# A change to a kernel

A Trainium2 kernel in Tile. Each change is traced through the code before it is run; then its result is given, and at the end why.

## The inputs

From the reference program:

~~~python
D_MODEL = 2048
BATCH = 1
SEQ = 512
DEPTH = 2
DIFF_HEADS = 8
DIFF_QK_DIM = 64
DIFF_V_DIM = 128
DIFF_WIDTH = DIFF_HEADS * DIFF_V_DIM
MLA_HEADS = 8
MLA_Q_RANK = 512
MLA_KV_RANK = 512
MLA_NOPE_DIM = 128
MLA_ROPE_DIM = 64
MLA_V_DIM = 128
MLA_WIDTH = MLA_HEADS * MLA_V_DIM
MIX_WIDTH = DIFF_WIDTH + MLA_WIDTH
IN_SIZES = (
    DIFF_HEADS * 2 * DIFF_QK_DIM,
    DIFF_HEADS * 2 * DIFF_QK_DIM,
    DIFF_WIDTH,
    DIFF_WIDTH,
    MLA_Q_RANK,
    MLA_KV_RANK,
    MLA_ROPE_DIM,
    MLA_WIDTH,
)
IN_WIDTH = sum(IN_SIZES)
ROPE_THETA = 10000.0
NUM_BUCKETS = 32
MAX_DISTANCE = 128
BLOCK_Q = 128
EPS = 1e-6
NEG_INF = -1e30
kernel_name = "hymba_diffattn_mla_hybrid"
_drawn_inputs = setup_inputs
def setup_inputs(seed: int = 0) -> dict:
    key = jax.random.key(seed)
    ks = jax.random.split(key, 12)
    f32 = jnp.float32
    x = jax.random.normal(ks[0], (BATCH, SEQ, D_MODEL), f32)
    norm_g = 1.0 + 0.02 * jax.random.normal(ks[1], (DEPTH, D_MODEL), f32)
    w_in = jax.random.normal(ks[2], (DEPTH, D_MODEL, IN_WIDTH), f32) * D_MODEL ** -0.5
    diff_lambda = 0.1 * jax.random.normal(ks[3], (DEPTH, 4, DIFF_QK_DIM), f32)
    diff_subln_g = 1.0 + 0.02 * jax.random.normal(ks[4], (DEPTH, DIFF_V_DIM), f32)
    rel_bias_table = 0.2 * jax.random.normal(ks[5], (NUM_BUCKETS, DIFF_HEADS), f32)
    mla_q_norm_g = 1.0 + 0.02 * jax.random.normal(ks[6], (DEPTH, MLA_Q_RANK), f32)
    w_uq = jax.random.normal(ks[7], (DEPTH, MLA_Q_RANK, MLA_HEADS * (MLA_NOPE_DIM + MLA_ROPE_DIM)), f32) * MLA_Q_RANK ** -0.5
    mla_kv_norm_g = 1.0 + 0.02 * jax.random.normal(ks[8], (DEPTH, MLA_KV_RANK), f32)
    w_ukv = jax.random.normal(ks[9], (DEPTH, MLA_KV_RANK, MLA_HEADS * (MLA_NOPE_DIM + MLA_V_DIM)), f32) * MLA_KV_RANK ** -0.5
    w_out = jax.random.normal(ks[10], (DEPTH, MIX_WIDTH, D_MODEL), f32) * MIX_WIDTH ** -0.5
    final_norm_g = 1.0 + 0.02 * jax.random.normal(ks[11], (D_MODEL,), f32)
    return {"x": x, "norm_g": norm_g, "w_in": w_in, "diff_lambda": diff_lambda,
            "diff_subln_g": diff_subln_g, "rel_bias_table": rel_bias_table,
            "mla_q_norm_g": mla_q_norm_g, "w_uq": w_uq, "mla_kv_norm_g": mla_kv_norm_g,
            "w_ukv": w_ukv, "w_out": w_out, "final_norm_g": final_norm_g}
def setup_inputs(seed=0):
    import zlib
    import numpy as np
    out = dict(_drawn_inputs(seed))
    spreads = {}
    factors = {'norm_g': 3.019,
     'diff_lambda': 3.331,
     'diff_subln_g': 6.796,
     'mla_q_norm_g': 8.0,
     'mla_kv_norm_g': 8.0,
     'final_norm_g': 2.905}
    for name, (base, spread) in spreads.items():
        noise = np.random.default_rng([zlib.crc32(name.encode()), seed]).standard_normal(out[name].shape)
        drawn = base * np.exp(spread * noise) if base else spread * noise
        out[name] = __import__('jax').numpy.asarray(drawn.astype(out[name].dtype))
    for name, factor in factors.items():
        out[name] = (out[name] * factor).astype(out[name].dtype)
    return out
~~~

## The kernel

This version passes the check below.

~~~python
import math
from contextlib import ExitStack
import concourse.bass as bass
import concourse.tile as tile
from concourse import mybir
from concourse.masks import make_identity
from concourse._compat import with_exitstack
F32 = mybir.dt.float32
F32R = mybir.dt.float32r
AF = mybir.ActivationFunctionType
ALU = mybir.AluOpType
AX = mybir.AxisListType
P = 128
T = 512
D = 2048
KC = D // P
DEPTH = 2
EW = 6208
C_Q, C_K, C_V, C_Z = 0, 1024, 2048, 3072
C_CQ, C_CKV, C_KR, C_ZB = 4096, 4608, 5120, 5184
EPS = 1e-6
NH = 8
MLA_SCALE = 192.0 ** -0.5
MLA_AT = {"S": (2.5, 3.5, 5.5, 7.5), "T": (5, 7, 9.5, 11), "A": (0.5, 1, 1.5, 2)}
DIFF_AT = {"S": (3, 4, 7, 10), "T": (6, 9, 13, 15), "A": (0.5, 1, 1.5, 2), "F": 5}
LAST_AT = {"S": (3, 4, 7, 10), "T": (6, 9, 13, 15), "A": (16.5, 17, 17.5, 18), "F": 20}
MIX_AT = 6
def after(at, n):
    return {k: tuple(v + n for v in vs) if k == "A" else vs + n if k == "F" else vs for k, vs in at.items()}
class WStream:
    def __init__(self, nc, pool, dma_ahead=2, split_ahead=1):
        self.nc, self.pool = nc, pool
        self.descs, self.raw, self.parts = [], {}, {}
        self.nd = self.ns = self.i = 0
        self.da, self.sa = dma_ahead, split_ahead
    def _dma(self, i):
        views, width, _ = self.descs[i]
        r = self.pool.tile([P, 1024], F32, tag="raw", name=f"raw{i}", bufs=2)
        for dst, src in views:
            self.nc.sync.dma_start(out=dst(r), in_=src)
        self.raw[i] = r
    def _split(self, i):
        nc = self.nc
        _, width, kind = self.descs[i]
        r = self.raw.pop(i)
        a = self.pool.tile([P, 1024], F32R, tag="whi", name=f"whi{i}", bufs=2)
        b = self.pool.tile([P, 1024], F32R, tag="wlo", name=f"wlo{i}", bufs=2)
        if kind == "kr":
            for t, k0 in ((a, 0), (b, 8)):
                tv = t.rearrange("p (k s c) -> p k s c", s=2, c=64)
                rv = r.rearrange("p (k c) -> p k c", c=64)[:, k0:k0 + 8, :]
                nc.scalar.copy(out=tv[:, :, 0, :], in_=rv)
                nc.vector.tensor_tensor(out=tv[:, :, 1, :], in0=rv, in1=tv[:, :, 0, :].bitcast(F32), op=ALU.subtract)
        else:
            nc.scalar.copy(out=a[:, :width], in_=r[:, :width])
            nc.vector.tensor_tensor(out=b[:, :width], in0=r[:, :width], in1=a[:, :width].bitcast(F32), op=ALU.subtract)
        self.parts[i] = (a, b)
    def ahead(self):
        while self.nd < min(self.i + self.da, len(self.descs)):
            self._dma(self.nd)
            self.nd += 1
        while self.ns < min(self.i + self.sa, len(self.descs)):
            self._split(self.ns)
            self.ns += 1
    def get(self, ahead=True):
        i = self.i
        self.i += 1
        if ahead:
            self.ahead()
        return self.parts.pop(i)
def run_jobs(ws, jobs, steps):
    steps = sorted(steps, key=lambda s: s[0])
    done = s = 0
    for n, gen in jobs:
        for _ in gen():
            done += 1
            n -= 1
            while s < len(steps) and steps[s][0] <= done:
                steps[s][1]()
                s += 1
        assert n == 0
    for _, f in steps[s:]:
        f()
@with_exitstack
def trunk(ctx, tc, x, norm_g, w_in, diff_lambda, diff_subln_g, rel_bias_table, mla_q_norm_g,
          w_uq, mla_kv_norm_g, w_ukv, w_out, final_norm_g, onehot, tables, out):
    nc = tc.nc
    x2 = x[0]
    out2 = out[0]
    sb = ctx.enter_context(tc.tile_pool(name="sb", bufs=1))
    psum = ctx.enter_context(tc.tile_pool(name="psum", bufs=1, space=bass.MemoryType.PSUM))
    dram = ctx.enter_context(tc.tile_pool(name="dram", bufs=1, space=bass.MemoryType.DRAM))
    ctx.enter_context(tc.manual_schedule(engines={mybir.EngineType.PE}))
    nc.scalar.preload_act_table_set("natural_log_exp_and_others")
    uid = [0]
    def t_(shape, dt, tag, bufs):
        uid[0] += 1
        return sb.tile(shape, dt, tag=tag, name=f"{tag}_{uid[0]}", bufs=bufs)
    def p_(tag, bufs):
        uid[0] += 1
        return psum.tile([P, T], F32, tag=tag, name=f"p{tag}_{uid[0]}", bufs=bufs)
    def tmp():
        return t_([P, T], F32, "tmp", 4)
    def f32(ap):
        return ap.bitcast(F32)
    ws = WStream(nc, sb)
    def b_half(src2d, c0, r0):
        def dst(r):
            return r.rearrange("p (k c) -> p k c", c=P)
        return ([(dst, src2d[r0:r0 + 1024, c0:c0 + P].rearrange("(k p) c -> p k c", p=P))], 1024, "std")
    def b_kouter(src2d, c0, j):
        def dst(r):
            return r.rearrange("p (k c) -> p k c", c=T)
        return ([(dst, src2d[j * 256:(j + 1) * 256, c0:c0 + T].rearrange("(k p) c -> p k c", p=P))], 1024, "std")
    def b_kr(src2d):
        def dst(r):
            return r.rearrange("p (k c) -> p k c", c=64)
        return ([(dst, src2d[:, C_KR:C_KR + 64].rearrange("(k p) c -> p k c", p=P))], 1024, "kr")
    def uq_view(src2d, c0, n):
        return src2d[:, c0:c0 + n].rearrange("(k p) c -> p k c", p=P)
    def b_uq(src2d, j):
        def part(o, n):
            return lambda r: r.rearrange("p (k c) -> p k c", c=256)[:, :, o:o + n]
        return ([(part(0, 192), uq_view(src2d, j * 384, 192)), (part(192, 64), uq_view(src2d, j * 384 + 320, 64))], 1024, "std")
    def b_uk(kv2d, h, uq2d=None):
        def dst(o):
            return lambda r: r[:, o:o + 512].rearrange("p (k c) -> p k c", c=P)
        views = [(dst(0), uq_view(kv2d, h * 256, P))]
        if uq2d is not None:
            views.append((dst(512), uq_view(uq2d, h * 192, P)))
        return (views, 512 * len(views), "std")
    def b_uv(src2d, q, j):
        views = []
        for k in range(2):
            def dst(r, k=k):
                return r[:, k * T:(k + 1) * T].rearrange("p (h c) -> p h c", c=P)
            row = (2 * j + k) * P
            views.append((dst, src2d[row:row + P, q * 1024:(q + 1) * 1024].rearrange("p (h c) -> p h c", c=256)[:, :, P:]))
        return (views, 1024, "std")
    ident = sb.tile([P, P], F32, name="ident")
    make_identity(nc, ident)
    ones = sb.tile([P, P], F32R, name="ones")
    ones_f = sb.tile([P, P], F32, name="ones_f")
    nc.vector.memset(ones_f, 1.0)
    nc.vector.tensor_copy(out=ones, in_=ones_f)
    eps = sb.tile([P, 1], F32, name="eps")
    nc.vector.memset(eps, EPS)
    NG = 32 + 16 + 8 + 8 + 2
    graw = t_([NG, P], F32, "graw", 1)
    nc.sync.dma_start(out=graw[0:32, :], in_=norm_g.rearrange("l (k p) -> (l k) p", p=P))
    nc.sync.dma_start(out=graw[32:48, :], in_=final_norm_g.rearrange("(k p) -> k p", p=P))
    nc.sync.dma_start(out=graw[48:56, :], in_=mla_q_norm_g.rearrange("l (k p) -> (l k) p", p=P))
    nc.sync.dma_start(out=graw[56:64, :], in_=mla_kv_norm_g.rearrange("l (k p) -> (l k) p", p=P))
    nc.sync.dma_start(out=graw[64:66, :], in_=diff_subln_g)
    xt = [None] * KC
    def fetch_x(k):
        xt[k] = t_([P, 4, P], F32, "mb", 8)
        nc.scalar.dma_start(out=xt[k], in_=x2[:, k * P:(k + 1) * P].rearrange("(t p) c -> p t c", p=P))
    for k in range(8):
        fetch_x(k)
    gps = p_("acc", 3)
    nc.tensor.transpose(out=gps[:, :NG], in_=graw, identity=ident[:NG, :NG])
    g = sb.tile([P, NG], F32, name="g")
    nc.vector.tensor_copy(out=g, in_=gps[:, :NG])
    def g_norm(l, k):
        return g[:, l * 16 + k:l * 16 + k + 1]
    def g_fin(k):
        return g[:, 32 + k:33 + k]
    def g_q(l, k):
        return g[:, 48 + l * 4 + k:49 + l * 4 + k]
    def g_kv(l, k):
        return g[:, 56 + l * 4 + k:57 + l * 4 + k]
    lam_init = [0.8 - 0.6 * math.exp(-0.3 * l) for l in range(DEPTH)]
    gsub = sb.tile([P, 2], F32, name="gsub")
    for l in range(DEPTH):
        nc.vector.tensor_scalar(out=gsub[:, l:l + 1], in0=g[:, 64 + l:65 + l], scalar1=1.0 - lam_init[l], scalar2=None, op0=ALU.mult)
    xres = dram.tile([DEPTH, KC, P, T], F32, name="xres")
    xh, xl = [None] * KC, [None] * KC
    def split_into(k, src, scale):
        hi = t_([P, T], F32R, f"xh{k}", 1)
        lo = t_([P, T], F32R, f"xl{k}", 1)
        if scale is None:
            nc.scalar.copy(out=hi, in_=src)
            nc.vector.tensor_tensor(out=lo, in0=src, in1=f32(hi), op=ALU.subtract)
        else:
            nc.scalar.activation(out=hi, in_=src, func=AF.Copy, scale=scale)
            nc.vector.scalar_tensor_tensor(out=lo, in0=src, scalar=scale, in1=f32(hi), op0=ALU.mult, op1=ALU.subtract)
        return hi, lo
    def load_x(k):
        ps = p_("tp", 2)
        for t in range(4):
            nc.tensor.transpose(out=ps[:, t * P:(t + 1) * P], in_=xt[k][:, t, :], identity=ident)
        if k + 8 < KC:
            fetch_x(k + 8)
        xr = t_([P, T], F32, "ma", 8)
        nc.vector.tensor_copy(out=xr, in_=ps)
        nc.gpsimd.dma_start(out=xres[0, k], in_=xr)
        xh[k], xl[k] = split_into(k, xr, g_norm(0, k))
        square_into(xr, k, KC - 1)
    def rsqrt_of(dst, src, n):
        shape = list(dst.shape)
        u, v = (tmp(), tmp()) if shape == [P, T] else [t_(shape, F32, f"rs{i}", 1) for i in range(2)]
        nc.scalar.activation(out=u, in_=src, func=AF.Identity, scale=1.0 / n, bias=eps[:, 0:1])
        nc.scalar.activation(out=dst, in_=u, func=AF.Ln)
        nc.scalar.activation(out=dst, in_=dst, func=AF.Exp, scale=-0.5)
        nc.scalar.activation(out=v, in_=dst, func=AF.Square)
        nc.vector.scalar_tensor_tensor(out=v, in0=u, scalar=-0.5, in1=v, op0=ALU.mult, op1=ALU.mult)
        nc.vector.scalar_tensor_tensor(out=dst, in0=v, scalar=1.5, in1=dst, op0=ALU.add, op1=ALU.mult)
    st = {}
    def square_into(src, i, last):
        sq = tmp() if i else t_([P, T], F32, "gate", 1)
        nc.scalar.activation(out=sq, in_=src, func=AF.Square)
        if i == 0:
            st["sq"] = sq
        else:
            nc.vector.tensor_tensor(out=st["sq"], in0=st["sq"], in1=sq, op=ALU.add)
        if i == last:
            st["sum"] = ones_sum(st["sq"])
    def ones_sum(acc):
        hi = t_([P, T], F32R, "kr", 2)
        lo = t_([P, T], F32R, "kr", 2)
        nc.scalar.copy(out=hi, in_=acc)
        nc.vector.tensor_tensor(out=lo, in0=acc, in1=f32(hi), op=ALU.subtract)
        def mm():
            ps = p_("acc", 3)
            nc.tensor.matmul(ps, ones, hi, start=True, stop=False)
            nc.tensor.matmul(ps, ones, lo, start=False, stop=True)
            return ps
        return mm
    def mm3(acc, wh, wl, rh, rl, first, last):
        nc.tensor.matmul(acc, wh, rh, start=first, stop=False)
        nc.tensor.matmul(acc, wh, rl, start=False, stop=False)
        nc.tensor.matmul(acc, wl, rh, start=False, stop=last)
    def job_proj(src2d, c0, evac, halves=(0, 1)):
        ws.descs += [b_half(src2d, c0, half * 1024) for half in halves]
        def gen():
            acc = p_("acc", 3)
            for i, half in enumerate(halves):
                hi, lo = ws.get()
                for k in range(8):
                    kc = half * 8 + k
                    c = slice(k * P, (k + 1) * P)
                    end = i == 1 and k == 7
                    mm3(acc, hi[:, c], lo[:, c], xh[kc], xl[kc], i == 0 and k == 0, end)
                    if end:
                        evac(acc)
                    if k % 2:
                        yield
        return 8, gen
    def job_kouter(src2d, c0, evac, xload):
        ws.descs += [b_kouter(src2d, c0, j) for j in range(8)]
        def gen():
            accs = [p_("acc", 3), p_("acc", 3), p_("s", 2), p_("s", 2)]
            xload(0)
            xload(1)
            for j in range(8):
                hi, lo = ws.get()
                for kk in range(2):
                    kc = 2 * j + kk
                    if kc + 2 < KC:
                        xload(kc + 2)
                    for i in range(4):
                        c = slice(kk * T + i * P, kk * T + (i + 1) * P)
                        mm3(accs[i], hi[:, c], lo[:, c], xh[kc], xl[kc], kc == 0, kc == KC - 1)
                        if kc == KC - 1:
                            evac(i)(accs[i])
                    yield
        return 16, gen
    def job_kr(src2d, evac):
        ws.descs.append(b_kr(src2d))
        def gen():
            acc = p_("acc", 3)
            ab = ws.get()
            for kc in range(KC):
                w = ab[kc // 8][:, (kc % 8) * P:(kc % 8 + 1) * P]
                nc.tensor.matmul(acc, w, xh[kc], start=kc == 0, stop=False)
                nc.tensor.matmul(acc, w, xl[kc], start=False, stop=kc == KC - 1)
                if kc == KC - 1:
                    evac(acc)
                if kc % 4 == 3:
                    yield
        return 4, gen
    def job_uq(src2d, j, cin):
        ws.descs.append(b_uq(src2d, j))
        def gen():
            hi, lo = ws.get()
            for o, evac in ((P, evac_qr), (0, evac_qn)):
                acc = p_("acc", 3)
                for kc in range(4):
                    c = cin[kc]
                    w = slice(kc * 256 + o, kc * 256 + o + P)
                    mm3(acc, hi[:, w], lo[:, w], c[:, 0, :], c[:, 1, :], kc == 0, kc == 3)
                    if kc == 3:
                        evac(acc)
                    if kc % 2:
                        yield
        return 4, gen
    def job_uk(kv2d, h, ckv, uq2d=None, cq=None):
        ws.descs.append(b_uk(kv2d, h, uq2d))
        def gen():
            hi, lo = ws.get()
            for o, evac, cin in ((0, evac_kn, ckv), (512, evac_qn, cq))[:1 if uq2d is None else 2]:
                acc = p_("acc", 3)
                for kc in range(4):
                    c = cin[kc]
                    w = slice(o + kc * P, o + (kc + 1) * P)
                    mm3(acc, hi[:, w], lo[:, w], c[:, 0, :], c[:, 1, :], kc == 0, kc == 3)
                    if kc == 3:
                        evac(acc)
                    if kc % 2:
                        yield
        return 2 if uq2d is None else 4, gen
    def job_v(blocks, parts, scaled_by):
        ws.descs += blocks
        n = 2 * len(blocks)
        def gen():
            accs = [p_("acc", 3), p_("acc", 3), p_("acc", 3), p_("o", 1)]
            v = t_([P, 2, 4 * T], F32R, "v", 1)
            for j in range(len(blocks)):
                hi, lo = ws.get()
                for kk in range(2):
                    kc = 2 * j + kk
                    xhi, xlo = parts(kc)
                    w = slice(kk * T, (kk + 1) * T)
                    for t in range(4):
                        c = slice(t * P, (t + 1) * P)
                        nc.tensor.matmul(accs[t], xhi[:, c], hi[:, w], start=kc == 0, stop=False)
                        nc.tensor.matmul(accs[t], xhi[:, c], lo[:, w], start=False, stop=False)
                        nc.tensor.matmul(accs[t], xlo[:, c], hi[:, w], start=False, stop=kc == n - 1)
                        if kc == n - 1:
                            vh, vl = v[:, 0, t * T:(t + 1) * T], v[:, 1, t * T:(t + 1) * T]
                            if scaled_by is None:
                                nc.scalar.copy(out=vh, in_=accs[t])
                                nc.vector.tensor_tensor(out=vl, in0=accs[t], in1=f32(vh), op=ALU.subtract)
                            else:
                                r = rstd[1][:, t:t + 1]
                                nc.scalar.activation(out=vh, in_=accs[t], func=AF.Copy, scale=r)
                                nc.vector.scalar_tensor_tensor(out=vl, in0=accs[t], scalar=r, in1=f32(vh), op0=ALU.mult, op1=ALU.subtract)
                        if t % 2:
                            yield
            st["v"] = v
        return 2 * n, gen
    def job_out_half(l, d, accs, ms):
        ws.descs.append(b_half(w_out[l], d * P, 1024))
        def gen():
            accs[d] = p_("acc", 3)
            hi, lo = ws.get()
            for k in range(8):
                c = slice(k * P, (k + 1) * P)
                mm3(accs[d], hi[:, c], lo[:, c], *ms[k], k == 0, False)
                if k % 2:
                    yield
        return 4, gen
    def job_out_rest(l, d, accs, ms, evac):
        ws.descs.append(b_half(w_out[l], d * P, 0))
        def gen():
            hi, lo = ws.get()
            for k in range(8):
                c = slice(k * P, (k + 1) * P)
                mm3(accs[d], hi[:, c], lo[:, c], *ms[8 + k], False, k == 7)
                if k == 7:
                    evac(accs[d])
                if k % 2:
                    yield
        return 4, gen
    def job_out_pair(l, accs, ms, evac):
        ws.descs += [b_half(w_out[l], d * P, 0) for d in range(2)]
        def gen():
            ws_ = [ws.get(), None]
            for d in range(2):
                if d:
                    ws_[1] = ws.get(False)
                for k in range(7):
                    c = slice(k * P, (k + 1) * P)
                    mm3(accs[d], ws_[d][0][:, c], ws_[d][1][:, c], *ms[8 + k], False, False)
                    if k % 2 or k == 6:
                        yield
            for d in range(2):
                c = slice(7 * P, 8 * P)
                mm3(accs[d], ws_[d][0][:, c], ws_[d][1][:, c], *ms[15], False, True)
                evac(d)(accs[d])
            ws.ahead()
            yield
        return 9, gen
    rstd = [None, None]
    def scaled(acc, dst):
        nc.vector.tensor_tensor(out=dst, in0=acc, in1=rstd[0], op=ALU.mult)
    def split2(dst, src):
        nc.scalar.copy(out=dst[:, 0, :], in_=src)
        nc.vector.tensor_tensor(out=dst[:, 1, :], in0=src, in1=f32(dst[:, 0, :]), op=ALU.subtract)
    def evac_c(lst):
        def f(acc):
            ct = t_([P, T], F32, "ma", 8)
            scaled(acc, ct)
            i = len(lst)
            lst.append(ct)
            square_into(ct, i, 3)
        return f
    def finish_c(lst, dst, gfun):
        def f():
            ps = st["sum"]()
            rc = tmp()
            rsqrt_of(rc, ps, 512)
            for i in range(4):
                cn = tmp()
                nc.vector.scalar_tensor_tensor(out=cn, in0=lst[i], scalar=gfun(i), in1=rc, op0=ALU.mult, op1=ALU.mult)
                c = t_([P, 2, T], F32R, "mb", 8)
                split2(c, cn)
                dst.append(c)
        return f
    def rope_shift(src, n):
        rot = tmp()
        for b in range(0, n, 64):
            nc.scalar.activation(out=rot[b:b + 32, :], in_=src[b + 32:b + 64, :], func=AF.Copy, scale=-1.0)
            nc.scalar.copy(out=rot[b + 32:b + 64, :], in_=src[b:b + 32, :])
        return rot
    def rope(src, n):
        rot = rope_shift(src, n)
        a = tmp()
        nc.vector.tensor_tensor(out=a[:n], in0=src[:n], in1=st["cos"][:n], op=ALU.mult)
        nc.vector.tensor_tensor(out=rot[:n], in0=rot[:n], in1=st["sin"][:n], op=ALU.mult)
        nc.vector.tensor_tensor(out=a[:n], in0=a[:n], in1=rot[:n], op=ALU.add)
        return a
    def evac_kr(acc):
        b = tmp()
        nc.scalar.copy(out=b[0:64, :], in_=acc[64:128, :])
        k = tmp()
        nc.vector.tensor_tensor(out=k[0:64, :], in0=acc[0:64, :], in1=b[0:64, :], op=ALU.add)
        nc.vector.tensor_tensor(out=k[0:64, :], in0=k[0:64, :], in1=rstd[0][0:64, :], op=ALU.mult)
        r = rope(k, 64)
        ka = t_([P, T], F32R, "kr", 2)
        kb = t_([P, T], F32R, "kr", 2)
        nc.scalar.copy(out=kb[0:64, :], in_=r[0:64, :])
        nc.scalar.copy(out=ka[64:128, :], in_=r[0:64, :])
        nc.vector.tensor_tensor(out=ka[0:64, :], in0=r[0:64, :], in1=f32(kb[0:64, :]), op=ALU.subtract)
        nc.vector.tensor_tensor(out=kb[64:128, :], in0=r[0:64, :], in1=f32(kb[0:64, :]), op=ALU.subtract)
        st["kr"] = (ka, kb)
    def evac_qr(acc):
        r = rope(acc, P)
        qa = t_([P, T], F32R, "sb", 2)
        qb = t_([P, T], F32R, "sb", 2)
        nc.scalar.copy(out=qa[0:64, :], in_=r[0:64, :])
        nc.scalar.copy(out=qb[64:128, :], in_=r[64:128, :])
        nc.vector.tensor_tensor(out=qa[64:128, :], in0=r[0:64, :], in1=f32(qa[0:64, :]), op=ALU.subtract)
        nc.vector.tensor_tensor(out=qb[0:64, :], in0=r[64:128, :], in1=f32(qb[64:128, :]), op=ALU.subtract)
        st["qr"] = (qa, qb)
    def evac_qn(acc):
        q = t_([P, 2, T], F32R, "qa", 1)
        split2(q, acc)
        st["q"] = q
    def evac_kn(acc):
        k = t_([P, 3, T], F32R, "ka", 1)
        split2(k, acc)
        st["k"] = k
    st["gates"] = []
    def evac_z(acc):
        z, e, r = tmp(), tmp(), tmp()
        scaled(acc, z)
        nc.vector.tensor_scalar(out=e, in0=z, scalar1=-87.0, scalar2=None, op0=ALU.max)
        nc.scalar.activation(out=e, in_=e, func=AF.Exp, scale=-1.0)
        nc.scalar.activation(out=r, in_=e, func=AF.Ln, bias=ones_f[:, 0:1])
        nc.scalar.activation(out=r, in_=r, func=AF.Exp, scale=-1.0)
        nc.vector.scalar_tensor_tensor(out=e, in0=e, scalar=1.0, in1=r, op0=ALU.add, op1=ALU.mult)
        nc.vector.scalar_tensor_tensor(out=e, in0=e, scalar=2.0, in1=r, op0=ALU.subtract, op1=ALU.mult)
        gate = t_([P, T], F32, "gate", 1)
        nc.vector.scalar_tensor_tensor(out=gate, in0=z, scalar=-1.0, in1=e, op0=ALU.mult, op1=ALU.mult)
        st["gates"].append(gate)
    def evac_dq(acc):
        q = tmp()
        scaled(acc, q)
        s = t_([P, 2, T], F32R, "qa", 1)
        nc.scalar.copy(out=s[0:64, 0, :], in_=q[0:64, :])
        nc.scalar.copy(out=s[64:128, 1, :], in_=q[64:128, :])
        nc.vector.tensor_tensor(out=s[64:128, 0, :], in0=q[0:64, :], in1=f32(s[0:64, 0, :]), op=ALU.subtract)
        nc.vector.tensor_tensor(out=s[0:64, 1, :], in0=q[64:128, :], in1=f32(s[64:128, 1, :]), op=ALU.subtract)
        st["q"] = s
    def evac_dk(acc):
        k = tmp()
        scaled(acc, k)
        s = t_([P, 3, T], F32R, "ka", 1)
        nc.scalar.copy(out=s[:, 2, :], in_=k)
        nc.scalar.copy(out=s[64:128, 0, :], in_=k[0:64, :])
        nc.scalar.copy(out=s[0:64, 1, :], in_=k[64:128, :])
        nc.vector.tensor_tensor(out=s[0:64, 0, :], in0=k[0:64, :], in1=f32(s[0:64, 2, :]), op=ALU.subtract)
        nc.vector.tensor_tensor(out=s[64:128, 1, :], in0=k[64:128, :], in1=f32(s[64:128, 2, :]), op=ALU.subtract)
        st["k"] = s
    PTW = 13 * P
    def softmax(ps, n, bias, scale, tag):
        s = t_([P, T], F32, tag, 2)
        m = t_([P, 2], F32, "m", 8)
        nc.vector.tensor_tensor_reduce(out=s[:, :n], in0=ps[:, :n], in1=bias, scale=-scale, scalar=3.0e38,
                                       op0=ALU.add, op1=ALU.min, accum_out=m[:, 0:1])
        nc.scalar.activation(out=s[:, :n], in_=s[:, :n], func=AF.Exp, scale=-1.0, bias=m[:, 0:1], accum_out=m[:, 1:2])
        nc.vector.reciprocal(out=m[:, 1:2], in_=m[:, 1:2])
        return s, m
    def transpose_w(h, qb, w):
        ps = p_("tp", 2)
        for kb in range(qb + 1):
            nc.tensor.transpose(out=ps[:, kb * P:(kb + 1) * P], in_=w[:, kb * P:(kb + 1) * P], identity=ident)
        n = (qb + 1) * P
        def view(t):
            return t.rearrange("p (b c) -> p b c", c=P)[:, qb:4 * qb + 1:3, :]
        pv = ps[:, :n].rearrange("p (b c) -> p b c", c=P)
        nc.scalar.copy(out=view(h["ph"]), in_=pv)
        nc.vector.tensor_tensor(out=view(h["pl"]), in0=pv, in1=f32(view(h["ph"])), op=ALU.subtract)
    def av(h, kb):
        if kb == 0:
            h["o"] = p_("o", 1)
        o = h["o"][:, kb * P:]
        r = slice(kb * 512, kb * 512 + 512 - kb * P)
        v = slice(kb * T + h["e"] * P, kb * T + (h["e"] + 1) * P)
        vh, vl = h["v"][:, 0, v], h["v"][:, 1, v]
        nc.tensor.matmul(o, vh, h["ph"][:, r], start=kb == 0, stop=False)
        nc.tensor.matmul(o, vh, h["pl"][:, r], start=False, stop=False)
        nc.tensor.matmul(o, vl, h["ph"][:, r], start=False, stop=kb == 3)
    def new_pt(h):
        h["ph"] = t_([P, PTW], F32R, "pth", 1)
        h["pl"] = t_([P, PTW], F32R, "ptl", 1)
    def schedule(at, s_step, t_step, av_step):
        return [(at[n][i], f(i)) for n, f in (("S", s_step), ("T", t_step), ("A", av_step)) for i in range(4)]
    def mla_steps(hd, done, at):
        parity = hd % 2
        h = {"e": hd % 4}
        def s_step(qb):
            def f():
                if qb == 0:
                    h.update(q=st["q"], k=st["k"], qr=st["qr"][parity])
                n = (qb + 1) * P
                c = slice(qb * P, (qb + 1) * P)
                ps = p_("s", 2)
                q, k, qr, (ka, kb) = h["q"], h["k"], h["qr"], st["kr"]
                mm3(ps[:, :n], q[:, 0, c], q[:, 1, c], k[:, 0, :n], k[:, 1, :n], True, False)
                if parity == 0:
                    nc.tensor.matmul(ps[:, :n], qr[:, c], ka[:, :n], start=False, stop=False)
                    nc.tensor.matmul(ps[:, :n], qr[0:64, c], kb[0:64, :n], start=False, stop=True)
                else:
                    nc.tensor.matmul(ps[:, :n], qr[:, c], kb[:, :n], start=False, stop=False)
                    nc.tensor.matmul(ps[:, :n], qr[64:128, c], ka[64:128, :n], start=False, stop=True)
                s, m = softmax(ps, n, st["mask"][:, 384 - qb * P:], MLA_SCALE, "sa")
                nc.scalar.activation(out=s[:, :n], in_=s[:, :n], func=AF.Copy, scale=m[:, 1:2])
                h[qb] = s
            return f
        def t_step(qb):
            def f():
                if qb == 0:
                    new_pt(h)
                transpose_w(h, qb, h.pop(qb))
            return f
        def av_step(kb):
            def f():
                if kb == 0:
                    h["v"] = st["v"]
                av(h, kb)
                if kb == 3:
                    m = t_([P, T], F32, "ma", 8)
                    nc.vector.tensor_tensor(out=m, in0=h["o"], in1=st["gates"].pop(0), op=ALU.mult)
                    done(m)
            return f
        return schedule(at, s_step, t_step, av_step)
    def diff_steps(l, hd, done, at):
        h = {"e": hd % 4}
        def s_step(qb):
            def f():
                if qb == 0:
                    h.update(q=st["q"], k=st["k"], b=st["bias"][hd])
                n = (qb + 1) * P
                c = slice(qb * P, (qb + 1) * P)
                p0, p1 = p_("s", 2), p_("s", 2)
                q, k = h["q"], h["k"]
                nc.tensor.matmul(p0[:, :n], q[:, 0, c], k[:, 0, :n], start=True, stop=False)
                nc.tensor.matmul(p1[:, :n], q[:, 1, c], k[:, 1, :n], start=True, stop=False)
                nc.tensor.matmul(p0[:, :n], q[0:64, 0, c], k[0:64, 2, :n], start=False, stop=True)
                nc.tensor.matmul(p1[:, :n], q[64:128, 1, c], k[64:128, 2, :n], start=False, stop=True)
                bias = h["b"][:, 384 - qb * P:]
                s0, m0 = softmax(p0, n, bias, 0.125, "sa")
                s1, m1 = softmax(p1, n, bias, 0.125, "sb")
                nc.scalar.activation(out=s0[:, :n], in_=s0[:, :n], func=AF.Copy, scale=m0[:, 1:2])
                nc.vector.tensor_tensor(out=m1[:, 1:2], in0=m1[:, 1:2], in1=nlam[:, l:l + 1], op=ALU.mult)
                nc.vector.scalar_tensor_tensor(out=s1[:, :n], in0=s1[:, :n], scalar=m1[:, 1:2], in1=s0[:, :n], op0=ALU.mult, op1=ALU.add)
                h[qb] = s1
            return f
        def t_step(qb):
            def f():
                if qb == 0:
                    new_pt(h)
                transpose_w(h, qb, h.pop(qb))
            return f
        def av_step(kb):
            def f():
                if kb == 0:
                    h["v"] = st["v"]
                av(h, kb)
                if kb == 3:
                    sq = tmp()
                    nc.scalar.activation(out=sq, in_=h["o"], func=AF.Square)
                    h["sum"] = ones_sum(sq)
            return f
        def fin():
            ps = h["sum"]()
            r = tmp()
            rsqrt_of(r, ps, 128)
            nc.vector.scalar_tensor_tensor(out=r, in0=h["o"], scalar=gsub[:, l:l + 1], in1=r, op0=ALU.mult, op1=ALU.mult)
            nc.vector.tensor_tensor(out=r, in0=r, in1=st["gates"].pop(0), op=ALU.mult)
            m = t_([P, 2, T], F32R, "mb", 8)
            split2(m, r)
            done(m)
        return schedule(at, s_step, t_step, av_step) + [(at["F"], fin)]
    nlam = sb.tile([P, 2], F32, name="nlam")
    brow = dram.tile([NH, P, 640], F32, name="brow")
    st["bias"] = {}
    def small_setup():
        lp = tmp()
        nc.gpsimd.dma_start(out=lp, in_=bass.AP(tensor=diff_lambda.tensor, offset=diff_lambda.offset, ap=[[0, P], [1, 512]]))
        lv = lp.rearrange("p (l a b c) -> p l a b c", l=2, a=2, b=2)
        pr = tmp()
        prv = pr[:, :256].rearrange("p (l a c) -> p l a c", l=2, a=2)
        for l in range(2):
            nc.vector.tensor_tensor(out=prv[:, l], in0=lv[:, l, :, 0, :], in1=lv[:, l, :, 1, :], op=ALU.mult)
        es = sb.tile([P, 4], F32, name="es")
        nc.vector.reduce_sum(out=es, in_=pr[:, :256].rearrange("p (a c) -> p a c", c=64), axis=AX.X)
        nc.scalar.activation(out=es, in_=es, func=AF.Exp)
        for l in range(2):
            nc.vector.tensor_tensor(out=nlam[:, l:l + 1], in0=es[:, 2 * l + 1:2 * l + 2], in1=es[:, 2 * l:2 * l + 1], op=ALU.subtract)
            nc.vector.tensor_scalar(out=nlam[:, l:l + 1], in0=nlam[:, l:l + 1], scalar1=-lam_init[l], scalar2=None, op0=ALU.add)
        tab = sb.tile([33, NH], F32, name="tab")
        nc.gpsimd.dma_start(out=tab[0:32, :], in_=rel_bias_table)
        nc.vector.tensor_scalar(out=tab[0:32, :], in0=tab[0:32, :], scalar1=8.0, scalar2=None, op0=ALU.mult)
        nc.vector.memset(tab[32:33, :], -8.0e30)
        oh = t_([33, 640], F32, "ptl", 1)
        nc.gpsimd.dma_start(out=oh, in_=onehot)
        tv = t_([NH, 640], F32, "pth", 1)
        for o, n in ((0, 512), (512, 128)):
            ps = p_("acc", 3)
            nc.tensor.matmul(ps[:NH, :n], tab, oh[:, o:o + n], start=True, stop=True)
            nc.vector.tensor_copy(out=tv[:, o:o + n], in_=ps[:NH, :n])
        nc.gpsimd.dma_start(out=brow, in_=bass.AP(tensor=tv.tensor, offset=tv.offset, ap=[list(tv.ap[0]), [0, P], [1, 640]]))
    def load_bias(hd):
        b = t_([P, T], F32, "cs", 3)
        v = brow[hd]
        nc.gpsimd.dma_start(out=b, in_=bass.AP(tensor=v.tensor, offset=v.offset + 127, ap=[[639, P], [1, T]]))
        st["bias"][hd] = b
    def load_tables():
        for i, n in enumerate(("cos", "sin", "mask")):
            st[n] = t_([P, T], F32, "cs", 3)
            nc.gpsimd.dma_start(out=st[n], in_=tables[i])
    def stats_x():
        ps = st["sum"]()
        r = t_([P, T], F32, "rstd", 1)
        rsqrt_of(r, ps, D)
        rstd[0] = r
        r4 = t_([P, 4], F32, "rstd4", 1)
        rsqrt_of(r4, token_sums(), D)
        rstd[1] = r4
    def token_sums():
        ps = p_("acc", 3)
        for t in range(4):
            nc.tensor.matmul(ps[:, t:t + 1], st["sq"][:, t * P:(t + 1) * P], ones_f[:, 0:1], start=t == 0, stop=t == 3)
        return ps[:, 0:4]
    all_jobs, all_steps = [], []
    def add(jobs, *steps):
        start = sum(n for n, _ in all_jobs)
        all_jobs.extend(jobs)
        all_steps.extend((start + at, f) for group in steps for at, f in group)
    ms = {}
    xnew = {}
    yt = {}
    for l in range(DEPTH):
        wi = w_in[l]
        last = l == DEPTH - 1
        cq, ckv, cqn, ckvn = [], [], [], []
        ecq, eckv = evac_c(cq), evac_c(ckv)
        def z_job(c0, wi=wi):
            return job_proj(wi, c0, evac_z)
        if l == 0:
            add([job_kouter(wi, C_CQ, lambda i, e=ecq: e, load_x)], [(14, stats_x)])
        else:
            add([job_proj(wi, C_CQ + i * P, ecq, (1, 0)) for i in range(4)], [(4.5, stats_x)])
        add([job_proj(wi, C_CKV + i * P, eckv) for i in range(4)],
            [(0.5, load_tables), (4, finish_c(cq, cqn, lambda i, l=l: g_q(l, i)))],
            [(16, small_setup)] if l == 0 else [])
        add([job_kr(wi, evac_kr)], [(2, finish_c(ckv, ckvn, lambda i, l=l: g_kv(l, i)))])
        mix = [None] * 16
        mslot = {}
        def keep(i, mix=mix, mslot=mslot):
            def f(m):
                mix[i] = m
                if i < 8:
                    mslot[8 + i] = (m[:, 0, :], m[:, 1, :])
            return f
        def kq_jobs(h, l=l, cqn=cqn, ckvn=ckvn):
            if h % 2:
                return [job_uk(w_ukv[l], h, ckvn, w_uq[l], cqn)]
            return [job_uq(w_uq[l], h // 2, cqn), job_uk(w_ukv[l], h, ckvn)]
        def v_mla(q, l=l, ckvn=ckvn):
            return job_v([b_uv(w_ukv[l], q, j) for j in range(2)], lambda kc: (ckvn[kc][:, 0, :], ckvn[kc][:, 1, :]), None)
        def v_diff(q, wi=wi):
            return job_v([b_kouter(wi, C_V + q * T, j) for j in range(8)], lambda kc: (xh[kc], xl[kc]), True)
        def d_jobs(h, wi=wi):
            return [job_proj(wi, C_Q + h * P, evac_dq), job_proj(wi, C_K + h * P, evac_dk)]
        add(kq_jobs(0))
        for h in range(NH):
            jobs = [z_job(C_ZB + h * P)] + ([v_mla(h // 4)] if h % 4 == 0 else [])
            jobs += kq_jobs(h + 1) if h < NH - 1 else d_jobs(0)
            add(jobs, mla_steps(h, keep(8 + h), after(MLA_AT, sum(n for n, _ in jobs))))
        accs = {}
        def split_mix(mix=mix, ms=mslot):
            for i in range(8):
                ms[i] = split_into(i, mix[8 + i], None)
        def out_evac(d, l=l, last=last):
            def f(acc):
                r = st["res"].pop(d)
                xn = t_([P, T], F32, "ma", 8) if d < 8 or last else tmp()
                nc.vector.tensor_tensor(out=xn, in0=acc, in1=r, op=ALU.add)
                if not last:
                    nc.gpsimd.dma_start(out=xres[l + 1, d], in_=xn)
                square_into(xn, d, -1 if last else KC - 1)
                if last:
                    nc.scalar.activation(out=xn, in_=xn, func=AF.Copy, scale=g_fin(d))
                elif d >= 8:
                    xh[d], xl[d] = split_into(d, xn, g_norm(l + 1, d))
                xnew[d] = xn
            return f
        def load_res(d, l=l):
            def f():
                r = t_([P, T], F32, "cs", 3)
                nc.gpsimd.dma_start(out=r, in_=xres[l, d])
                st.setdefault("res", {})[d] = r
            return f
        for h in range(NH):
            bias = [(0, lambda h=h: [load_bias(i) for i in ((0, 1) if h == 0 else (h + 1,)) if i < NH])]
            jobs = [z_job(C_Z + h * P)]
            if h < NH - 1:
                jobs += ([v_diff(h // 4)] if h % 4 == 0 else []) + d_jobs(h + 1)
                add(jobs, bias, diff_steps(l, h, keep(h), after(DIFF_AT, sum(n for n, _ in jobs))))
            else:
                jobs += [job_out_half(l, 0, accs, mslot), job_out_half(l, 1, accs, mslot), job_out_pair(l, accs, mslot, out_evac)]
                add(jobs, [(0, load_res(0)), (0, load_res(1)), (MIX_AT, split_mix), (22, load_res(2))],
                    diff_steps(l, h, keep(h), LAST_AT))
        def tail_steps(d):
            def f():
                ps = p_("tp", 2)
                for t in range(4):
                    nc.tensor.transpose(out=ps[:, t * P:(t + 1) * P], in_=xnew[d][:, t * P:(t + 1) * P], identity=ident)
                q, o = divmod(d, 4)
                for t in range(4):
                    if o == 0:
                        i = 4 * q + t
                        yt[t, q] = t_([P, T], F32, f"x{'hl'[i // 8]}{8 + i % 8}", 1)
                    eng = nc.scalar.copy if t % 2 else nc.vector.tensor_copy
                    eng(out=yt[t, q][:, o * P:(o + 1) * P], in_=ps[:, t * P:(t + 1) * P])
            return f
        def next_split(l=l):
            for k in range(8):
                xh[k], xl[k] = split_into(k, xnew[k], g_norm(l + 1, k))
        for d in range(2, KC):
            pre = [(1, load_res(d + 1))] if d + 1 < KC else []
            post = [(2, tail_steps(d - 1))] if last else []
            if last and d == 2:
                post = [(1, tail_steps(0)), (3, tail_steps(1))]
            add([job_out_half(l, d, accs, mslot), job_out_rest(l, d, accs, mslot, out_evac(d))], pre, post)
        if not last:
            add([], [(0, next_split)])
        else:
            add([], [(0, tail_steps(KC - 1))])
    def finish():
        r = sb.tile([P, 4], F32, name="rfin")
        rsqrt_of(r, token_sums(), D)
        for q in range(4):
            for t in range(4):
                y = yt[t, q]
                if t % 2:
                    nc.scalar.activation(out=y, in_=y, func=AF.Copy, scale=r[:, t:t + 1])
                else:
                    nc.vector.tensor_scalar(out=y, in0=y, scalar1=r[:, t:t + 1], scalar2=None, op0=ALU.mult)
                nc.sync.dma_start(out=out2[t * P:(t + 1) * P, q * T:(q + 1) * T], in_=y)
    ws.ahead()
    run_jobs(ws, all_jobs, all_steps)
    finish()
_INS = ['x', 'norm_g', 'w_in', 'diff_lambda', 'diff_subln_g', 'rel_bias_table', 'mla_q_norm_g',
        'w_uq', 'mla_kv_norm_g', 'w_ukv', 'w_out', 'final_norm_g']
_OUTS = [((1, 512, 2048), 'float32')]
def _shape_constants():
    import numpy as np
    f = np.float32
    dist = 511 - np.arange(640)
    n = np.maximum(dist, 0)
    nf = np.maximum(n, 1).astype(f)
    large = 16 + (np.log(nf / f(16)) / f(math.log(128 / 16)) * f(16)).astype(np.int32)
    bucket = np.where(n < 16, n, np.minimum(large, 31))
    onehot = np.zeros((33, 640), f)
    onehot[bucket, np.arange(640)] = 1.0
    onehot[:32, dist < 0] = 0.0
    onehot[32, dist < 0] = 1.0
    inv = f(1.0) / (f(10000.0) ** (np.arange(0, 64, 2, dtype=f) / f(64)))
    ang = np.arange(T, dtype=f)[:, None] * inv[None, :].astype(f)
    ang = np.concatenate([ang, ang, ang, ang], axis=1).T
    mask = np.where(np.arange(T)[None, :] - 384 > np.arange(P)[:, None], f(-1e30), f(0))
    return onehot, np.stack([np.cos(ang), np.sin(ang), mask]).astype(f)
def kernel(**inputs):
    import numpy as _np
    import concourse.bacc as _bacc
    import concourse.tile as _tile
    from concourse import mybir as _mybir
    from concourse.bass_utils import run_bass_kernel_spmd as _run
    nc = _bacc.Bacc("TRN2", target_bir_lowering=False, num_devices=1)
    arrays, args = {}, []
    onehot, tables = _shape_constants()
    given = [(n, inputs[n]) for n in _INS] + [("onehot", onehot), ("tables", tables)]
    for name, a in given:
        a = _np.ascontiguousarray(a)
        arrays[f"in_{name}_dram"] = a
        args.append(nc.dram_tensor(f"in_{name}_dram", a.shape, _mybir.dt.from_np(a.dtype), kind="ExternalInput").ap())
    for i, (shape, dtype) in enumerate(_OUTS):
        dt = _mybir.dt.from_np(_np.dtype(dtype))
        args.append(nc.dram_tensor(f"out_{i}_dram", shape, dt, kind="ExternalOutput").ap())
    with _tile.TileContext(nc) as tc:
        trunk(tc, *args)
    r = _run(nc, [arrays], core_ids=[0])
    got = tuple(r.results[0][f"out_{i}_dram"] for i in range(len(_OUTS)))
    return got[0]
~~~

## The check

Each version is built for the chip and then run in the instruction-level simulator with its race detector on. The run must end, and the outputs must be finite and agree with the reference within bounds. A version can fail by a data race, a semaphore race, a deadlock, NaN or inf, wrong values, a read of memory that it has not written, or a refusal by the build. The simulator fills memory that was never written with NaN and refuses most reads of bytes that still belong to an earlier tile. Tile gives a tile its slot at its first write; tiles of one tag take their slots in the order in which the code first writes them, while other ready work may be reordered; a deadlock over slots is found when the kernel is built. The race detector takes semaphore waits and drains, with what follows from them, as order. Queue order serves between TensorE's matmuls and transposes, except in the row-tile case below; on another engine it does not order a compute instruction's write after an earlier compute instruction's read, whatever the distance. It also counts as data races, when nothing orders them, two engines on one PSUM bank and 32-partition quadrant, reads included; two matmuls from different row tiles of one tiling mode into one bank and quadrant; and two Pool instructions in which different Q7 cores both read or both write the same 16 partitions, the cores being counted from each operand's start partition. A wait on an engine's compute instruction covers its earlier compute instructions. Most reads of SBUF or PSUM bytes last written under another tensor's name are refused, padding included.

## Change 1, to the kernel above

~~~diff
--- before.py
+++ after.py
@@ -22,9 +22,10 @@
 NH = 8
 MLA_SCALE = 192.0 ** -0.5
 MLA_AT = {"S": (2.5, 3.5, 5.5, 7.5), "T": (5, 7, 9.5, 11), "A": (0.5, 1, 1.5, 2)}
+FIRST_AT = {"S": (2.5, 3.5, 5.5, 7.5), "T": (5, 7, 9.5, 11), "A": (0.5, 1, 1.5, 2)}
 DIFF_AT = {"S": (3, 4, 7, 10), "T": (6, 9, 13, 15), "A": (0.5, 1, 1.5, 2), "F": 5}
 LAST_AT = {"S": (3, 4, 7, 10), "T": (6, 9, 13, 15), "A": (16.5, 17, 17.5, 18), "F": 20}
-MIX_AT = 6
+MIX_AT = 4
 def after(at, n):
     return {k: tuple(v + n for v in vs) if k == "A" else vs + n if k == "F" else vs for k, vs in at.items()}
 class WStream:
@@ -90,7 +91,7 @@
     sb = ctx.enter_context(tc.tile_pool(name="sb", bufs=1))
     psum = ctx.enter_context(tc.tile_pool(name="psum", bufs=1, space=bass.MemoryType.PSUM))
     dram = ctx.enter_context(tc.tile_pool(name="dram", bufs=1, space=bass.MemoryType.DRAM))
-    ctx.enter_context(tc.manual_schedule(engines={mybir.EngineType.PE}))
+    ctx.enter_context(tc.manual_schedule(engines={mybir.EngineType.PE, mybir.EngineType.SP, mybir.EngineType.Pool}))
     nc.scalar.preload_act_table_set("natural_log_exp_and_others")
     uid = [0]
     def t_(shape, dt, tag, bufs):
@@ -145,35 +146,47 @@
     nc.vector.tensor_copy(out=ones, in_=ones_f)
     eps = sb.tile([P, 1], F32, name="eps")
     nc.vector.memset(eps, EPS)
-    NG = 32 + 16 + 8 + 8 + 2
-    graw = t_([NG, P], F32, "graw", 1)
-    nc.sync.dma_start(out=graw[0:32, :], in_=norm_g.rearrange("l (k p) -> (l k) p", p=P))
-    nc.sync.dma_start(out=graw[32:48, :], in_=final_norm_g.rearrange("(k p) -> k p", p=P))
-    nc.sync.dma_start(out=graw[48:56, :], in_=mla_q_norm_g.rearrange("l (k p) -> (l k) p", p=P))
-    nc.sync.dma_start(out=graw[56:64, :], in_=mla_kv_norm_g.rearrange("l (k p) -> (l k) p", p=P))
-    nc.sync.dma_start(out=graw[64:66, :], in_=diff_subln_g)
     xt = [None] * KC
     def fetch_x(k):
         xt[k] = t_([P, 4, P], F32, "mb", 8)
         nc.scalar.dma_start(out=xt[k], in_=x2[:, k * P:(k + 1) * P].rearrange("(t p) c -> p t c", p=P))
-    for k in range(8):
+    fetch_x(0)
+    gvecs = {}
+    def fetch_g(key, vecs, eng):
+        n = sum(v.shape[0] for v in vecs)
+        raw = t_([n, P], F32, "graw", 1)
+        o = 0
+        for v in vecs:
+            eng.dma_start(out=raw[o:o + v.shape[0], :], in_=v)
+            o += v.shape[0]
+        gvecs[key] = raw
+    def turn_g(key):
+        raw = gvecs[key]
+        n = raw.shape[0]
+        ps = p_("tp", 2)
+        nc.tensor.transpose(out=ps[:, :n], in_=raw, identity=ident[:n, :n])
+        gvecs[key] = sb.tile([P, n], F32, name=f"g{key}")
+        nc.vector.tensor_copy(out=gvecs[key], in_=ps[:, :n])
+    def g_norm(l, k):
+        return gvecs["n"][:, l * 16 + k:l * 16 + k + 1]
+    def g_fin(k):
+        return gvecs["r"][:, k:k + 1]
+    def g_q(l, k):
+        return gvecs["r"][:, 16 + l * 4 + k:17 + l * 4 + k]
+    def g_kv(l, k):
+        return gvecs["r"][:, 24 + l * 4 + k:25 + l * 4 + k]
+    fetch_g("n", [norm_g.rearrange("l (k p) -> (l k) p", p=P)], nc.scalar)
+    for k in range(1, 8):
         fetch_x(k)
-    gps = p_("acc", 3)
-    nc.tensor.transpose(out=gps[:, :NG], in_=graw, identity=ident[:NG, :NG])
-    g = sb.tile([P, NG], F32, name="g")
-    nc.vector.tensor_copy(out=g, in_=gps[:, :NG])
-    def g_norm(l, k):
-        return g[:, l * 16 + k:l * 16 + k + 1]
-    def g_fin(k):
-        return g[:, 32 + k:33 + k]
-    def g_q(l, k):
-        return g[:, 48 + l * 4 + k:49 + l * 4 + k]
-    def g_kv(l, k):
-        return g[:, 56 + l * 4 + k:57 + l * 4 + k]
     lam_init = [0.8 - 0.6 * math.exp(-0.3 * l) for l in range(DEPTH)]
     gsub = sb.tile([P, 2], F32, name="gsub")
-    for l in range(DEPTH):
-        nc.vector.tensor_scalar(out=gsub[:, l:l + 1], in0=g[:, 64 + l:65 + l], scalar1=1.0 - lam_init[l], scalar2=None, op0=ALU.mult)
+    def rest_of_g():
+        fetch_g("r", [final_norm_g.rearrange("(k p) -> k p", p=P), mla_q_norm_g.rearrange("l (k p) -> (l k) p", p=P),
+                      mla_kv_norm_g.rearrange("l (k p) -> (l k) p", p=P), diff_subln_g], nc.gpsimd)
+    def turn_rest():
+        turn_g("r")
+        for l in range(DEPTH):
+            nc.vector.tensor_scalar(out=gsub[:, l:l + 1], in0=gvecs["r"][:, 32 + l:33 + l], scalar1=1.0 - lam_init[l], scalar2=None, op0=ALU.mult)
     xres = dram.tile([DEPTH, KC, P, T], F32, name="xres")
     xh, xl = [None] * KC, [None] * KC
     def split_into(k, src, scale):
@@ -190,6 +203,8 @@
         ps = p_("tp", 2)
         for t in range(4):
             nc.tensor.transpose(out=ps[:, t * P:(t + 1) * P], in_=xt[k][:, t, :], identity=ident)
+        if k == 0:
+            turn_g("n")
         if k + 8 < KC:
             fetch_x(k + 8)
         xr = t_([P, T], F32, "ma", 8)
@@ -247,10 +262,10 @@
                     if k % 2:
                         yield
         return 8, gen
-    def job_kouter(src2d, c0, evac, xload):
+    def job_kouter(src2d, c0, accs, xload):
         ws.descs += [b_kouter(src2d, c0, j) for j in range(8)]
         def gen():
-            accs = [p_("acc", 3), p_("acc", 3), p_("s", 2), p_("s", 2)]
+            accs.extend([p_("s", 2), p_("s", 2), p_("o", 1), p_("acc", 3)])
             xload(0)
             xload(1)
             for j in range(8):
@@ -262,8 +277,6 @@
                     for i in range(4):
                         c = slice(kk * T + i * P, kk * T + (i + 1) * P)
                         mm3(accs[i], hi[:, c], lo[:, c], xh[kc], xl[kc], kc == 0, kc == KC - 1)
-                        if kc == KC - 1:
-                            evac(i)(accs[i])
                     yield
         return 16, gen
     def job_kr(src2d, evac):
@@ -652,7 +665,7 @@
         rsqrt_of(r4, token_sums(), D)
         rstd[1] = r4
     def token_sums():
-        ps = p_("acc", 3)
+        ps = p_("tp", 2)
         for t in range(4):
             nc.tensor.matmul(ps[:, t:t + 1], st["sq"][:, t * P:(t + 1) * P], ones_f[:, 0:1], start=t == 0, stop=t == 3)
         return ps[:, 0:4]
@@ -672,13 +685,15 @@
         def z_job(c0, wi=wi):
             return job_proj(wi, c0, evac_z)
         if l == 0:
-            add([job_kouter(wi, C_CQ, lambda i, e=ecq: e, load_x)], [(14, stats_x)])
+            acc4 = []
+            add([job_kouter(wi, C_CQ, acc4, load_x)],
+                [(2, rest_of_g), (13, turn_rest), (17.5, stats_x), (18, lambda e=ecq, aa=acc4: [e(a) for a in aa])])
         else:
             add([job_proj(wi, C_CQ + i * P, ecq, (1, 0)) for i in range(4)], [(4.5, stats_x)])
         add([job_proj(wi, C_CKV + i * P, eckv) for i in range(4)],
-            [(0.5, load_tables), (4, finish_c(cq, cqn, lambda i, l=l: g_q(l, i)))],
+            [(0.5, load_tables), (9 if l == 0 else 4, finish_c(cq, cqn, lambda i, l=l: g_q(l, i)))],
             [(16, small_setup)] if l == 0 else [])
-        add([job_kr(wi, evac_kr)], [(2, finish_c(ckv, ckvn, lambda i, l=l: g_kv(l, i)))])
+        add([job_kr(wi, evac_kr), z_job(C_ZB)], [(2, finish_c(ckv, ckvn, lambda i, l=l: g_kv(l, i)))])
         mix = [None] * 16
         mslot = {}
         def keep(i, mix=mix, mslot=mslot):
@@ -690,7 +705,7 @@
         def kq_jobs(h, l=l, cqn=cqn, ckvn=ckvn):
             if h % 2:
                 return [job_uk(w_ukv[l], h, ckvn, w_uq[l], cqn)]
-            return [job_uq(w_uq[l], h // 2, cqn), job_uk(w_ukv[l], h, ckvn)]
+            return [job_uk(w_ukv[l], h, ckvn), job_uq(w_uq[l], h // 2, cqn)]
         def v_mla(q, l=l, ckvn=ckvn):
             return job_v([b_uv(w_ukv[l], q, j) for j in range(2)], lambda kc: (ckvn[kc][:, 0, :], ckvn[kc][:, 1, :]), None)
         def v_diff(q, wi=wi):
@@ -699,13 +714,14 @@
             return [job_proj(wi, C_Q + h * P, evac_dq), job_proj(wi, C_K + h * P, evac_dk)]
         add(kq_jobs(0))
         for h in range(NH):
-            jobs = [z_job(C_ZB + h * P)] + ([v_mla(h // 4)] if h % 4 == 0 else [])
+            jobs = ([z_job(C_ZB + h * P)] if h else []) + ([v_mla(h // 4)] if h % 4 == 0 else [])
             jobs += kq_jobs(h + 1) if h < NH - 1 else d_jobs(0)
-            add(jobs, mla_steps(h, keep(8 + h), after(MLA_AT, sum(n for n, _ in jobs))))
+            add(jobs, mla_steps(h, keep(8 + h), after(MLA_AT if h else FIRST_AT, sum(n for n, _ in jobs))))
         accs = {}
-        def split_mix(mix=mix, ms=mslot):
-            for i in range(8):
+        def split_mix(i, mix=mix, ms=mslot):
+            def f():
                 ms[i] = split_into(i, mix[8 + i], None)
+            return f
         def out_evac(d, l=l, last=last):
             def f(acc):
                 r = st["res"].pop(d)
@@ -734,7 +750,7 @@
                 add(jobs, bias, diff_steps(l, h, keep(h), after(DIFF_AT, sum(n for n, _ in jobs))))
             else:
                 jobs += [job_out_half(l, 0, accs, mslot), job_out_half(l, 1, accs, mslot), job_out_pair(l, accs, mslot, out_evac)]
-                add(jobs, [(0, load_res(0)), (0, load_res(1)), (MIX_AT, split_mix), (22, load_res(2))],
+                add(jobs, [(0, load_res(0)), (0, load_res(1)), (22, load_res(2))] + [(MIX_AT + 0.75 * i, split_mix(i)) for i in range(8)],
                     diff_steps(l, h, keep(h), LAST_AT))
         def tail_steps(d):
             def f():
~~~

### Trace

1. Hunks in order.
 - Constants: `FIRST_AT` is added, equal to `MLA_AT`. `MIX_AT` goes from 6 to 4.
 - `manual_schedule` now covers PE, SP and Pool.
 - Gain vectors: one 66-row `graw` becomes two tiles of 32 and 34 rows under the same tag (bufs 1), turned through `tp` PSUM into `gn` and `gr`.
 - `load_x(0)` calls `turn_g("n")`.
 - `job_kouter` takes a list and uses `s, s, o, acc`. Its evacuation leaves the loop.
 - `token_sums` moves from `acc` to `tp`.
 - Layer 0 steps are now `rest_of_g` 2, `turn_rest` 13, `stats_x` 17.5, evacuation 18 and `finish_c(cq)` 9 into the next group.
 - `z_job(C_ZB)` for head 0 moves behind `job_kr`. In even `kq_jobs`, uk comes before uq.
 - `split_mix` becomes eight steps, 0.75 apart.

2. Gain indices. The rows of "r" are final 16, q 8, kv 8, subln 2, so n = 34. `g_fin` reads 0-15, `g_q` reads 16+4l+k (16-23), `g_kv` reads 24-31, `gsub` reads 32 and 33. All agree. The 34 rows are all written by the four DMAs before the transpose reads `raw`, and `ident[:34,:34]` fits.

3. Is a gain read before it is written? `g_norm(0,0)` is first used in `split_into` at the end of `load_x(0)`, after `turn_g("n")`. `g_q` is first used at absolute step 16+9=25, and `turn_rest` runs at 13. `gsub` and `g_fin` come far later. `graw` has one slot: "r" is first written at done=2, and its previous user's last reader is the transpose in `load_x(0)`, traced before done=1. The slot comes free.

4. The `tp` tag in `load_x(0)` (2 slots): ps of x0, then ps of gn. `load_x(1)` needs a third tile, and both copies out stand earlier in the code. The new `fetch_x(8)` position relative to the transposes of `xt[0]` is still after them, so the `mb` slot frees.

5. Space. Bytes per partition: raw/whi/wlo 24576, xh/xl 65536, mb 32768, ma 16384, tmp 8192, gate 2048, kr 4096, v 16384, pth/ptl 13312, qa 4096, ka 6144, sa+sb 8192, cs 6144, rstd 2048, ident/ones/ones_f 1536, graw 512. That is 211968. The old `g` is 264, padded to 288. `m` takes 256 and nine small tiles take 288, giving 212800 against about 208 KiB. The new `gn` 128 plus `gr` 136 (160 padded) is also 288, so the total is unchanged. `gn` and `gr` have distinct names. That the default tag follows the name, with a subscript target, is not printed. It is a small residual doubt.

6. PSUM in layer 0. `accs` takes s0, s1, o and one acc, held until step 18. Loads use `tp` only. The first CKV job takes the second acc at done=16. At done=18 `stats_x` calls `st["sum"]()`, the third acc. `token_sums` would have been a fourth acc tile while `acc4[3]` was still unread, but it now takes `tp`. `turn_rest` at 13 also uses `tp`, evacuated at once. The evacuation at 18 then frees s, s, o and acc. CKV job 1 asks for acc at 24, after that. The S steps and `job_v` ask for `s` and `o` much later. There is no cycle.

7. Does the step order hold? Sorted keys are 16.5 `load_tables`, 17.5 `stats_x`, 18 evacuation. `rstd[0]` is set before `scaled` reads it. CKV job 0 evacuates just before done=24, so `rstd` exists there too. `load_x(15)` happens before done=14 (kc=13), so `st["sum"]` is the x sum at 17.5.

8. Can `st["sum"]` or `st["sq"]` be overwritten too soon with `finish_c` at 25? The first CKV evacuation (before 24) replaces `st["sq"]`. Only i == 3 replaces `st["sum"]`, which is just before done=48. At 25 `st["sum"]` is still the cq sum. `gate` (1 slot): the x sq is last read by `token_sums` at 17.5, the cq sq is written at 18 and read by `ones_sum` there, and the ckv sq follows. `kr` (2 slots): x halves are read at 17.5, cq halves written at 18 and read at 25, ckv halves at 48. `ma` (8 slots): four cq plus one ckv tile are live at 25. It closes.

9. Moved z job. Group: kr 4, z 8; `finish_c(ckv)` at 2. The ckv sum halves in `kr` are read at 2, before `evac_kr` takes both slots at 4. The acc tiles are kr, sum and z, three at most. The gate of head 0 is written at 12, after the ckv sq had its last reader. Head 0's group is v_mla 8 + kq(1) 4 = 12, so AV ends at 14 and pops gate 0. Head 1's gate is written at 12+8=20. One gate slot suffices, and the list stays first in, first out.

10. Head 0 steps inside v_mla. The S steps run at 3, 4, 6, 8 and use `s`. The T steps run at 5, 7, 10, 11 and use `tp`. v_mla holds 3 acc and `o`, all copied out by 8, and AV takes `o` at 13. `evac_kn` of head 1 writes `ka` (1 slot) near 10, after the last S at 8. `sa`: S0 and S1 live, T0 at 5 before S2 at 6, T1 at 7 before S3 at 8.

11. uk before uq. For h = 1, 3 and 5 the jobs are z 8, uk 2, uq 4. `ka` is rewritten near 10, and `sb` and `qa` later. The S steps of h finish at 8 and captured their tiles at qb 0. Descriptor order in `ws.descs` follows creation order inside the list, which is also the run order, for kr→z, uk→uq and v→kq alike.

12. `split_mix` at 4. Is `xh{0}` still read by the last z job? That job uses halves (0,1); kc 0-7 are traced before the fourth yield, and the step fires at done=4. The tags xh0-xh7 have no later reader of the old tiles. Firing points are 4,5,6,7,7,8,9,10. `job_out_half(0)` reads ms[0],ms[1] after 8, ms[2],ms[3] after 9, ms[4],ms[5] after 10, ms[6],ms[7] after 11. ms[6] exists at 9 and ms[7] at 10. The closure binds i by argument. `ma` readers end before `out_evac` writes new `ma` tiles.

13. In-order SP and Pool. Each SP load (raw i+1) needs only the split of i-1, which is earlier code. Pool's DMAs are the xres stores, the gain loads of `rest_of_g`, tables, the loads and the store of `small_setup`, bias and residual loads. Each depends on earlier code only. cs (3 slots): bias 7, res 0, res 1, then res 2 at 22 after the last S at 10. With every slot's last accessor earlier in code, a fixed queue order cannot close a cycle. Semaphores are generated, and the DMA waits remain on completion.

14. Weighing. Nothing found fails. The riskiest access is `split_into` onto xh0-7 at step 4, closed by the half order `(0, 1)`. Next is the fourth accumulator held to step 18, closed by `ps = p_("tp", 2)` in `token_sums`. The forecast is a pass.

Verdict before the run: it passes the check (chance of passing: 89 in 100).

### Result

The version passed the check.

## Why change 1 passed

A near version deadlocked:

~~~text
DeadlockException: Deadlock detected!
Tile whi10_713 (needed by I-715, InstTensorCopy from kernel.py::56) is waiting for a slot of tag 'whi' of pool 'sb' (bufs=2); all of that tag's slots are held by whi8_597, whi9_628.
Tile pacc_111_650 (needed by I-651, InstMatmult from kernel.py::241) is waiting for a slot of tag 'acc' of pool 'psum' (bufs=3); all of that tag's slots are held by pacc_107_625, pacc_10_107, pacc_11_108.
Tile raw12_746 (needed by I-747, InstDMACopy from kernel.py::41) is waiting for a slot of tag 'raw' of pool 'sb' (bufs=2); all of that tag's slots are held by raw10_626, raw11_711.
[cut]
~~~

From that version to this one:

~~~diff
--- before.py
+++ after.py
@@ -164,5 +164,5 @@
         raw = gvecs[key]
         n = raw.shape[0]
-        ps = p_("acc", 3)
+        ps = p_("tp", 2)
         nc.tensor.transpose(out=ps[:, :n], in_=raw, identity=ident[:n, :n])
         gvecs[key] = sb.tile([P, n], F32, name=f"g{key}")
@@ -266,5 +266,5 @@
         ws.descs += [b_kouter(src2d, c0, j) for j in range(8)]
         def gen():
-            accs.extend([p_("acc", 3), p_("acc", 3), p_("s", 2), p_("s", 2)])
+            accs.extend([p_("s", 2), p_("s", 2), p_("o", 1), p_("acc", 3)])
             xload(0)
             xload(1)
@@ -666,5 +666,5 @@
         rstd[1] = r4
     def token_sums():
-        ps = p_("acc", 3)
+        ps = p_("tp", 2)
         for t in range(4):
             nc.tensor.matmul(ps[:, t:t + 1], st["sq"][:, t * P:(t + 1) * P], ones_f[:, 0:1], start=t == 0, stop=t == 3)
~~~

The tightest place is the `acc` tag, with three slots, when layer 0 turns from the C_CQ job to the first C_KV job. The code takes `accs` at the start and reads it only at step 18, after `stats_x` at 17.5 has made `rstd[0]`. The first C_CKV `job_proj` takes its accumulator at step 16, and its evacuation also needs `rstd[0]`. `stats_x` then asks for an `acc` tile for the x sum.

With `accs.extend([p_("s", 2), p_("s", 2), p_("o", 1), p_("acc", 3)])` the demand is one plus one plus one, exactly three.

The near version put two of the four in `acc`. Its message names `pacc_10_107` and `pacc_11_108` (those two) and `pacc_107_625` (the C_CKV accumulator) as holders. By the uid count `pacc_111_650` is the x sum: `load_tables` takes 108 to 110 in between. All three holders wait for evacuations that need `rstd[0]`, which needs the waiting sum. The `whi` and `raw` lines are likely the weight stream stalled behind the stuck matmul.

The rule comes from the check's text and the message: a tile takes its slot at first write, and when all of its tag's slots are held by tiles whose release depends on the waiting tile, that gives a deadlock at build. Nothing reached a chip.

The trace in hindsight. The forecast was right. Step 6 decided it: `acc4[3]`, the first C_CKV accumulator and the x sum fill three slots, and all four evacuations follow at 18. Step 6 is false in "would have been a fourth acc tile while `acc4[3]` was still unread", if meant as live tiles: `rsqrt_of(r, ps, D)` has read the x sum before `token_sums` is called, so that slot comes free and at most three are live. Step 14 is false in "closed by `ps = p_("tp", 2)` in `token_sums`": the `accs.extend` line closes it; `token_sums` left on `acc` with that line in place was not run. Step 5's sum recounts to 212800 of about 208 KiB, and the pass settles its doubt about default tags for `gn` and `gr`.

To carry over. When accumulators are held past the end of their job until a statistic is ready, count the PSUM tiles of their tag live at that moment, including the next job's accumulator and the tile that the statistic itself needs.
